# A change to a kernel

A Trainium2 kernel in raw Bass. Each change is traced through the code before it is run; then its result is given, and at the end why.

## The inputs

From the reference program:

~~~python
D_MODEL = 1024
BATCH = 1
SEQ = 512
DEPTH = 2
CHUNK = 64
NORM_EPS = 1e-6
FFN_HALF = 0.5
D_FF = 2816
A_HEAD_DIM = 64
A_WIDTH = D_MODEL // 2
A_HEADS = A_WIDTH // A_HEAD_DIM
W_LORA = 64
A_LORA = 64
G_LORA = 128
GN_EPS = 64e-5
A_PROJ = 3 * A_WIDTH + W_LORA + A_LORA + G_LORA
A_SPLITS = (A_WIDTH, 2 * A_WIDTH, 3 * A_WIDTH, 3 * A_WIDTH + W_LORA,
            3 * A_WIDTH + W_LORA + A_LORA)
B_WIDTH = D_MODEL // 2
B_BLOCKS = 8
B_BLOCK_DIM = B_WIDTH // B_BLOCKS
CONV_WIDTH = 4
LRU_C = 8.0
IN_PROJ = A_PROJ + 2 * B_WIDTH
C_HEAD_DIM = 64
C_HEADS = D_MODEL // C_HEAD_DIM
C_WIDTH = C_HEADS * C_HEAD_DIM
Q_BLOCK = 128
HEAD_DIM = 64
A_GROUPS = 4
A_WIDTH_2 = A_GROUPS * HEAD_DIM
A_CHUNK = 128
B_HEADS = 4
B_WIDTH_2 = B_HEADS * HEAD_DIM
RET_CHUNK = 128
ROPE_BASE = 10000.0
C_HEADS_2 = 8
C_KV_HEADS = 2
C_WIDTH_2 = C_HEADS_2 * HEAD_DIM
C_KV_WIDTH = C_KV_HEADS * HEAD_DIM
CMP_BLOCK = 32
CMP_STRIDE = 16
SEL_BLOCK = 64
N_SEL = 8
WINDOW = 512
CONV_WIDTH_2 = 3
def setup_inputs(seed=0):
    out = dict(first_inputs(seed))
    for name, value in second_inputs(seed + 1).items():
        if name != "x":
            out[name + "_2"] = value
    return out
def setup_inputs(seed=0):
    import zlib
    import numpy as np
    out = dict(_drawn_inputs(seed))
    spreads = {}
    factors = {'l0_k_k': 3.532, 'l0_gate_a_b': 8.0, 'l0_gate_x_b': 8.0}
    for name, (base, spread) in spreads.items():
        noise = np.random.default_rng([zlib.crc32(name.encode()), seed]).standard_normal(out[name].shape)
        drawn = base * np.exp(spread * noise) if base else spread * noise
        out[name] = __import__('jax').numpy.asarray(drawn.astype(out[name].dtype))
    for name, factor in factors.items():
        out[name] = (out[name] * factor).astype(out[name].dtype)
    return out
~~~

## The kernel

This version passes the check below. Parts that the changes do not touch are left out, as marked.

~~~python
import numpy as np
import concourse.bass as bass
from concourse import mybir
from contextlib import ExitStack
F32 = mybir.dt.float32
F32R = mybir.dt.float32r
BF16 = mybir.dt.bfloat16
ALU = mybir.AluOpType
ACT = mybir.ActivationFunctionType
AX = mybir.AxisListType.X
T = 512
D = 1024
DFF = 2816
NF = 22
CH = 8
# ... lines 16 to 18 left out
N_ADA = 96
ALPHA = 4.0 ** 0.25
def param_columns():
    cols = []
# ... lines 23 to 32 left out
    at, out = 0, {}
# ... lines 34 to 37 left out
PC, NPC = param_columns()
# ... lines 39 to 89 left out
    at, where, arr = 0, {}, []
# ... lines 91 to 97 left out
FFN1, MIX0, FFN2, FFN3, MIX1, FFN4, HYB0, CONV0, HYB1, CONV1 = range(10)
# ... lines 99 to 108 left out
    def did(self, *events):
        self.count += 1
        for event in events:
            self.table[event] = (self.handle.name, self.count)
        return self.handle
# ... lines 114 to 116 left out
    def wait_ge(self, *events):
        for event in events:
            if not self.table:
                continue
            name, count = self.table[event]
            if self.passed.get(name, 0) < count:
                self.passed[name] = count
                self.engine.wait_ge(self.handles[name], count)
class Ring:
    def __init__(self, buffers):
        self.buffers, self.ended, self.held = buffers, [()] * len(buffers), set()
        self.all, self.at, self.where, self.former = tuple(range(len(buffers))), {}, {}, {}
    def plan(self, name, *ended, hold=False, group=None):
        group = group or self.all
        at = self.at.get(group, 0)
# ... lines 132 to 134 left out
        self.at[group] = at + 1
# ... lines 136 to 142 left out
    def before(self, *name):
        return self.former[name]
# ... lines 145 to 217 left out
GAINS = {FFN1: "l0_ffn1_pre_g", MIX0: "l0_mix_pre_g", FFN2: "l0_ffn2_pre_g", FFN3: "l1_ffn1_pre_g",
         MIX1: "l1_mix_pre_g", FFN4: "l1_ffn2_pre_g"}
LN_NEXT = {HYB0: ("ln1_g_20", "ln1_b_20", 0, 3), CONV0: ("ln2_g_20", "ln2_b_20", 1, 0),
# ... lines 221 to 227 stand in the diff
def pieces_by_halves(s):
    return 14 if s in ROOT_MEAN_SQUARE and CHUNKS_OUT[s] == 22 else 16
CHUNKS_OUT = [22, 8, 22, 22, 8, 22, 8, 22, 8, 22]
HYB_TILES = [4, 2, 5, 3, 12, 13, 0, 1, 6, 7, 8, 9, 10, 11, 14, 15]
# ... lines 232 to 244 left out
def build(nc, a, order, known):
    ctx = ExitStack()
    with ctx:
# ... lines 248 to 252 left out
        def signal(name):
            return Signal(semaphore(name), table)
        cur = [16512]
        def place(name, cols, dt=F32, at=None):
            if at is None:
# ... lines 258 to 264 stand in the diff
        MXA, _ = place("MXA", 8 * T, at=sph_at)
        MXB, _ = place("MXB", 8 * T, at=spl_at)
        HH, h_at = place("HH", 8 * T, F32R)
        HL, _ = place("HL", 8 * T, F32R)
        Yh, _ = place("Yh", 8 * T, at=h_at)
        AH, a_at = place("AH", NF * T, F32R)
        AL, al_at = place("AL", NF * T, F32R)
# ... lines 272 to 277 stand in the diff
        ADA, _ = place("ADA", 1024)
        PCT, _ = place("PCT", NPC)
        CST, _ = place("CST", 3 * 128)
        MOD, _ = place("MOD", 96)
        SML, _ = place("SML", 48)
        SEL, _ = place("SEL", 32)
        ADS, _ = place("ADS", 32)
        LNM, _ = place("LNM", 48)
        Ya, _ = place("Ya", 8 * T, at=a_at)
        YLa, _ = place("YLa", 4 * T, at=h_at)
        YLb, _ = place("YLb", 4 * T, at=h_at + 8 * T * 4)
        LBS, _ = place("LBS", 4 * T, at=h_at + 12 * T * 4)
# ... lines 290 to 292 left out
        pe_done, act_done = signal("s_tensor_done"), signal("s_scalar_done")
        dve_done, pool_done = signal("s_vector_done"), signal("s_gpsimd_done")
        hi_ready, lo_ready = signal("s_weight_hi_ready"), signal("s_weight_lo_ready")
# ... lines 296 to 301 stand in the diff
            sig.count += 16
            table[event] = (sig.handle.name, sig.count)
            return sig.handle
# ... lines 305 to 307 left out
            return a["cst"][:, o:o + sum(cplace[n][1] for n in names)]
        def hp(k, lo=0, hi=T):
            return HH[:, k * T + lo:k * T + hi], HL[:, k * T + lo:k * T + hi]
# ... lines 311 to 317 stand in the diff
            return AH[:, m * T:(m + 1) * T]
        def al(m):
            return AL[:, m * T:(m + 1) * T]
# ... lines 321 to 364 left out
        STAGES = [((3, 0), (2, 128)), ((1, 0),), ((0, 0),)]
        WIDTH, AT_SP = [384, 384, 512], [0, 384, 768]
        def hyb_places(s):
# ... lines 368 to 372 left out
            H.update(C1=C1, PERM=C1[:, 0:128], CAUS=C1[:, 128:256], COS=C1[:, 256:768], SIN=C1[:, 768:1280],
# ... lines 374 to 381 left out
                     wsv=H["ws"].rearrange("p (g t) -> p g t", g=4),
                     PTC=[RS[:], ACC[:]], PP=[WK[:, w1 + 2560 * i:w1 + 2560 * i + 2560] for i in range(2)],
                     PT=WK[:, w1 + 5120:w1 + 7680], ST=[SCRX[:, 16 * i:16 * i + 16] for i in range(2)],
                     CA=MASK2[:, 0:128], IR=MASK2[:, 128:256])
# ... lines 386 to 392 stand in the diff
            return BASE[s] + CHUNKS[s] - 1 + min(AHEAD + -((7 - m) * CHUNKS_OUT[s] // 8) - 1, AHEAD - 1)
        def out_of(s):
            return Yh if s in NAMES or s in (CONV0, CONV1) else Y0 if s == MIX0 else Y1 if s == MIX1 else Ya
        def mixed(k):
            return (ah(4 + k), ah(k)) if k < 4 else hp(k)
# ... lines 398 to 403 left out
        ps = Ring([b for b in banks])
# ... lines 405 to 635 left out
            else:
                plan_conv(s)
        def tensor_program(e):
# ... lines 639 to 645 stand in the diff
                    for q in range(4):
                        mm = e.matmul(ps["adamm", b][32 * q:32 * q + 32, 0:8], SEL[:], ADS[:, q:32:4], start=True,
                                      stop=True, skip_group_check=True)
                    mm.then_inc(pe_done.did(("adamm", b)))
            def blocks(name, k0, c0, n=1):
                c, p = tile[0] // CH, tile[0] % CH
                if p == 0:
                    begin_chunk(c)
                for i in range(n):
                    order.append((name, k0, c0 + 128 * i))
                tile[0] += n
                o = (c % NSPL) * 1024 + p * 128
                used = [("used", c)] if tile[0] % CH == 0 else []
                return SPH[:, o:o + 128 * n], SPL[:, o:o + 128 * n], used
# ... lines 660 to 666 left out
            def first_by_halves(s, wname, cols):
                H0, H1 = HALVES
                held, freed = [], []
                def high(k, i, cs):
                    hh, b = hp(k)[0], ps["proj", s, i]
# ... lines 672 to 695 left out
                for k in range(AHEAD_TILES_LN):
                    w.wait_ge(("hh", s, k))
                    for i in range(EARLY_TILES_LN):
                        high(k, i, H1)
                    w.wait_ge(("hl", s, k))
                    for i in range(EARLY_TILES_LN):
                        low(k, i, H1)
                for k in range(AHEAD_TILES_LN):
                    for i in range(EARLY_TILES_LN, 6):
                        high(k, i, slice(0, T))
                        mm = low(k, i, slice(0, T))
# ... lines 707 to 712 stand in the diff
                    whole, held = AHEAD_TILES, []
                    for k in range(whole):
                        hh, hl = hp(k)
                        cs, tiles = HALVES[0], []
                        w.wait_ge(("hhh", s, k))
                        for i in range(6):
                            if k == 0:
                                w.wait_ge(*ps.before("proj", s, i))
                            wh, wl, used = blocks(wname, k * 128, cols[i])
                            tiles.append((wh, wl, used))
                            b = ps["proj", s, i][:, cs]
                            e.matmul(b, wh, hh[:, cs], start=k == 0, stop=False, skip_group_check=True)
# ... lines 725 to 732 left out
                    for k, tiles in enumerate(held):
                        hh, hl = hp(k)
                        cs = HALVES[1]
                        w.wait_ge(("hh", s, k))
                        for i, (wh, wl, used) in enumerate(tiles):
                            b = ps["proj", s, i][:, cs]
                            e.matmul(b, wh, hh[:, cs], start=False, stop=False, skip_group_check=True)
                            e.matmul(b, wl, hh[:, cs], start=False, stop=False, skip_group_check=True)
                        w.wait_ge(("hl", s, k))
                        for i, (wh, wl, used) in enumerate(tiles):
                            mm = e.matmul(ps["proj", s, i][:, cs], wh, hl[:, cs], start=False, stop=False,
                                          skip_group_check=True)
                            if used:
                                mm.then_inc(pe_done.did(*used))
# ... lines 747 to 752 stand in the diff
                    hh, hl = hp(k)
                    halves = []
                    w.wait_ge(("hh", s, k))
                    for i in range(6):
                        if k == 0:
                            w.wait_ge(*ps.before("proj", s, i))
                        wh, wl, used = blocks(wname, k * 128, cols[i])
                        halves.append((wh, wl, used))
                        e.matmul(ps["proj", s, i][:], wh, hh, start=k == 0, stop=False, skip_group_check=True)
                        e.matmul(ps["proj", s, i][:], wl, hh, start=False, stop=False, skip_group_check=True)
                    w.wait_ge(("hl", s, k))
# ... lines 764 to 772 left out
            def project_tokens(s, grp, n, wname, c0, at6=None):
                for k in range(8):
# ... lines 775 to 777 left out
                    for c in range(4):
                        if k == 0:
                            w.wait_ge(*ps.before("vp", s, grp, c))
                        hh, hl = hp(k, 128 * c, 128 * c + 128)
# ... lines 782 to 788 left out
            def sum_of_squares(s):
                w.wait_ge(("xacc", s, 7), ("boot_pool",), ("cst",), *ps.before("xsum", s))
                e.matmul(ps["xsum", s][:], MEANM, ACC[:], start=True, stop=True).then_inc(pe_done.did(("xsum", s)))
# ... lines 792 to 809 left out
            def project_out(s, wname, kt, pairs, ready, begin=0, end=None):
                tail, order_, split = [], list(out_order(kt, EARLY_OUT.get(s))), by_halves(s)
                tail_at = len(order_) - pieces_by_halves(s)
                for n, (m, k, first, last) in list(enumerate(order_))[begin:end]:
# ... lines 814 to 829 left out
                    if k == 0 and m == 5 and s >= HYB0:
                        w.wait_ge(("yacc", s, 3), *ps.before("yhalf", s))
                        e.matmul(ps["yhalf", s][:], MEANM, ACC[:], start=True, stop=True).then_inc(
# ... lines 833 to 854 left out
            def last_of_sum(s, half):
# ... lines 856 to 860 left out
                e.matmul(b, MEANM, ACC[:, cs], start=False, stop=True).then_inc(
# ... lines 862 to 869 left out
            def ffn(s):
                n = NAMES[s]
                cols = [c0 + m * 128 for m in range(NF) for c0 in (0, DFF)]
# ... lines 873 to 878 left out
            def conv(s):
                l = (s - CONV0) // 2
                cols = [c0 + m * 128 for m in range(NF) for c0 in (0, DFF)]
# ... lines 882 to 885 left out
            def mix0(s):
                cols = [128 * m for m in MIX0_TILES]
                R, K, V, LO, GLO = [0, 1, 2, 3], [4, 5, 6, 7], [8, 9, 10, 11], 12, 13
# ... lines 889 to 1127 left out
            def mix1(s):
                cols = [128 * m for m in range(16)]
# ... lines 1130 to 1142 left out
                def scores(n):
                    m, tiles = n // 3, STAGES[n % 3]
# ... lines 1145 to 1183 left out
                def values(n):
                    m, tiles = n // 3, STAGES[n % 3]
# ... lines 1186 to 1207 left out
            def hyb(s):
                l = (s - HYB0) // 2
                wn = f"w_in_2{l}"
                cols = [128 * m for m in HYB_TILES]
# ... lines 1212 to 1384 left out
        def scalar_program(e):
            w = Waits(e, handles, known)
            halved = [0]
            def halve_to(c):
                while halved[0] <= min(c, a["chunks"] - 1):
                    n = halved[0]
                    w.wait_ge(("raw", item_of(n)), *([("used", n - NSPL)] if n >= NSPL else []))
                    q, r = n % NSPL * 1024, item_of(n) % NRAW * 1024
                    e.activation(SPH[:, q:q + 1024], RAW[:, r:r + 1024], ACT.Copy).then_inc(hi_ready.did(("hi", n)))
                    halved[0] += 1
            def ln_exp_table():
                e.preload_act_table_set("natural_log_exp_and_others")
            def rsqrt_of(src, out, eps, scale, first, second, load=True):
                if load:
                    ln_exp_table()
                e.activation(out, src, ACT.Ln, bias=eps, scale=scale).then_inc(act_done.did(first))
                w.wait_ge(first)
                e.activation(out, out, ACT.Exp, scale=-0.5).then_inc(act_done.did(second))
            def rsqrt_of_x(s, *free):
                w.wait_ge(("xsum", s), *free)
                rsqrt_of(ps["xsum", s][:], RS[:], EPS6, 1.0, ("xln", s), ("rs", s), s == 0)
            def square_of_half(s, m, half):
                cs = HALVES[half]
                w.wait_ge(("out", s, m) if half else ("outh", s, m), *scr.before("yq", s, m))
                e.activation(scr["yq", s, m][:, cs], (ps["out", s, m] if half else ps["outh", s, m])[:, cs],
                             ACT.Square).then_inc(act_done.did(("ysq", s, m) if half else ("ysqh", s, m)))
# ... lines 1411 to 1425 left out
            def squares_of_x(s, k):
                if s not in GAINS:
                    return
                if k == 0:
                    w.wait_ge(("ysum", s - 1), ("x", s, 0))
                    e.activation(ACC[:], xt(0), ACT.Square).then_inc(act_done.did(("xsq", s, 0)))
                else:
                    w.wait_ge(("x", s, k), *scr.before("xq", s, k))
                    e.activation(scr["xq", s, k], xt(k), ACT.Square).then_inc(act_done.did(("xsq", s, k)))
            def norm_by_halves(s, *free):
                split, n = by_halves(s), s + 1
                for m in range(8):
# ... lines 1438 to 1442 left out
                    elif m == 0:
                        w.wait_ge(("out", s, 0), ("xsum", s), *([("rcolp",)] if s == MIX1 else []))
                        e.activation(ACC[:], ps["out", s, 0][:], ACT.Square).then_inc(act_done.did(("ysq", s, 0)))
                    else:
                        w.wait_ge(("out", s, m), *scr.before("yq", s, m))
                        e.activation(scr["yq", s, m], ps["out", s, m][:], ACT.Square).then_inc(
# ... lines 1449 to 1465 left out
                for k in range(AHEAD_TILES, 8):
                    next_tile(n, k, ("out", s, 7))
                    if k == 2 or k % 2:
                        halve_to(BASE[n] + 3 + k // 2 - (k == 2))
            def next_tile(s, k, free):
                if s > a["last"]:
                    return
                hi, lo = hp(k)
# ... lines 1474 to 1480 stand in the diff
                    else:
                        w.wait_ge(*scr.before("xq", s, k))
                        e.activation(scr["xq", s, k], xt(k), ACT.Square).then_inc(act_done.did(("xsq", s, k)))
                elif k:
                    w.wait_ge(("hx", s, k), free)
                    e.activation(hi, scr["hx", s, k], ACT.Copy).then_inc(act_done.did(("hh", s, k)))
            def x_of_norm(s, k):
                gname, bname = (f"ln{1 + s % 2}_{g}_2{(s - HYB0) // 2}" for g in "gb")
                w.wait_ge(("ysc", s, k))
                e.activation(xt(k), out_of(s)[:, k * T:(k + 1) * T], ACT.Identity, scale=pc(gname, k),
# ... lines 1491 to 1500 left out
            def ffn(s):
# ... lines 1502 to 1504 left out
                for m in range(NF):
                    halve_to(ahead_of(s, 2 * m + 1))
                    w.wait_ge(("gate", s, m))
                    e.activation(scr["g", s, m], scr["g", s, m], ACT.Silu).then_inc(act_done.did(("silu", s, m)))
# ... lines 1509 to 1511 left out
            def mix0(s):
# ... lines 1513 to 1515 left out
                K, V, LO, GLO, AA, KK = [4, 5, 6, 7], [8, 9, 10, 11], 12, 13, [14, 15, 16, 17], [18, 19, 20, 21]
# ... lines 1517 to 1523 left out
                def prep(j, q):
                    if q == 0:
                        w.wait_ge(("pw0", 1 + j), *([("bonmm", j - 2)] if j >= 2 else ()))
                        e.activation(KQ[j % 2], wk(K[j]), ACT.Square, scale=pc("l0_k_k", j)).then_inc(
                            act_done.did(("kq", j)))
                        w.wait_ge(("sz", j), ("halved_b",))
                        e.activation(LW[j], ps["sz", j][:], ACT.Tanh, scale=0.5, bias=pc("l0_w0", j)).then_inc(
                            act_done.did(("lw_t", j)))
                        w.wait_ge(("sa", j))
                        e.activation(wk(AA[j]), ps["sa", j][:], ACT.Tanh, scale=0.5, bias=pc("l0_a0", j)).then_inc(
                            act_done.did(("aa_t", j)))
                        e.activation(wk(KK[j]), wk(K[j]), ACT.Copy, scale=pc("l0_k_k", j)).then_inc(
                            act_done.did(("kk0", j)))
                        w.wait_ge(("lw_t", j))
                        e.activation(LW[j], LW[j], ACT.Identity, scale=DECAY, bias=DECAY).then_inc(
                            act_done.did(("lw1", j)))
                    elif q == 1:
# ... lines 1541 to 1544 left out
                        e.activation(KQ[j % 2], KQ[j % 2], ACT.Exp, scale=-0.5).then_inc(
# ... lines 1546 to 1548 left out
                    elif q == 2:
# ... lines 1550 to 1555 left out
                        e.activation(scr["cw", j], scr["cw", j], ACT.Exp, scale=-1.0).then_inc(
                            act_done.did(("enx", j)))
                for i in range(22):
                    halve_to(min(ahead_of(s, i), BASE[s] + 21))
                    m = MIX0_TILES[i]
                    if i < 14:
                        w.wait_ge(("pe0", i), ("om",), *ah_free(s))
                        e.activation(wk(m), scr["pc0", i], ACT.Copy, scale=om[:, m:m + 1]).then_inc(
# ... lines 1564 to 1567 left out
                    elif i == 14:
                        w.wait_ge(("pw0", 13))
                        e.activation(wk(GLO), wk(GLO), ACT.Tanh, scale=0.5).then_inc(act_done.did(("glo_t",)))
# ... lines 1571 to 1575 left out
                def lru(what, j):
# ... lines 1577 to 1581 left out
                    elif what == "tanh":
                        w.wait_ge(("gates", j), ("halved_b",), *([("h_", j - 2)] if j >= 2 else []))
                        g, ab, xb = [ps["gates", j, h] for h in range(2)], pc("l0_gate_a_b", j), pc("l0_gate_x_b", j)
                        lo, hi = slice(0, 64), slice(64, 128)
                        e.activation(L["A"][lo], g[0][lo], ACT.Tanh, scale=0.5, bias=ab[lo])
                        e.activation(L["A"][hi], g[1][hi], ACT.Tanh, scale=0.5, bias=ab[hi]).then_inc(
                            act_done.did(("gta", j)))
                        e.activation(L["M2"][lo], g[0][hi], ACT.Tanh, scale=0.5, bias=xb[hi])
                        e.activation(L["M2"][hi], g[1][lo], ACT.Tanh, scale=0.5, bias=xb[lo]).then_inc(
                            act_done.did(("gtx", j)))
                    elif what == "p2":
                        w.wait_ge(("lam8",), ("iu", j), ("gta", j))
                        e.activation(L["M2"], L["A"], ACT.Tanh, scale=s2[:, j:j + 1], bias=s2[:, j:j + 1]).then_inc(
# ... lines 1595 to 1685 left out
            def mix1(s):
# ... lines 1687 to 1724 left out
                for half in range(2):
# ... lines 1726 to 1728 left out
                    for c in range(4):
                        w.wait_ge(("vp", s, half, c), ("rcol",), *ah_free(s))
                        e.activation(wk(16 + 2 * c, 2)[:, 512 * half:512 * half + 512], ps["vp", s, half, c][:], ACT.Copy,
                                     scale=rcol[:, c:c + 1]).then_inc(act_done.did(("v", half, c)))
# ... lines 1733 to 1744 left out
            def norm_with_mean(s, l, o, *free):
# ... lines 1746 to 1769 left out
                def ahead(k, half):
                    if Y is Yh:
                        x_of_half(s, k, half)
                    if half and 6 in split:
                        cs, at = HALVES[1], 16 * (s - HYB0)
                        w.wait_ge(("ysc", s, k), ("mods",), *scr.before("hx", n, k))
                        e.activation(scr["hx", n, k][:, cs], Y[:, k * T:(k + 1) * T][:, cs], ACT.Identity,
                                     scale=LNM[:, at + k:at + k + 1], bias=LNM[:, at + 8 + k:at + 9 + k]).then_inc(
# ... lines 1778 to 1869 left out
            def hyb(s):
# ... lines 1871 to 1879 left out
                def pieces(at):
                    for what, *x in sorted(HYB_PIECES.get(at, ()), key=lambda piece: piece[0] == "cs"):
# ... lines 1882 to 1891 left out
                        elif what == "sgmean":
                            for hf in range(2):
                                q = scr["sgq", s, hf].rearrange("p (c g d) -> p c g d", c=2, g=4)
                                w.wait_ge(("sgc", s), *scr.before("sgq", s, hf))
                                e.activation(q, H["VA"][:, 2 * hf:2 * hf + 2], ACT.Square).then_inc(
                                    act_done.did(("sgsq", s, hf)))
                        elif what == "rety":
# ... lines 1899 to 1901 left out
                            if j == 0:
                                ln_exp_table()
                                w.wait_ge(("sgr", s, 1))
                                e.activation(H["VV"], H["VV"], ACT.Ln, bias=EPS5, scale=1.0 / 64).then_inc(
                                    act_done.did(("sgln", s)))
                                w.wait_ge(("sgln", s))
                                e.activation(H["VV"], H["VV"], ACT.Exp, scale=-0.5).then_inc(act_done.did(("sgrs", s)))
                        elif what == "gmean":
                            j = x[0]
                            w.wait_ge(("gy", s, j), *scr.before("gq", s, j))
                            e.activation(scr["gq", s, j], wk(QB[j]), ACT.Square).then_inc(act_done.did(("gq", s, j)))
# ... lines 1913 to 1970 left out
                e.activation(H["GT"].rearrange("p (c x) -> p c x", c=4), gsrc, ACT.Tanh, scale=0.5).then_inc(
                    act_done.did(("gtt", s)))
                scores(0, 2)
                for m in range(8):
# ... lines 1975 to 1991 left out
                    if 1 <= m <= 4:
                        k = m - 1
                        w.wait_ge(("vp", s, 1, 3), ("sgo", s, k) if k < 2 else ("gnl0", s, k - 2))
                        e.activation(hp(k)[0], wk((U + QB)[k]), ACT.Copy).then_inc(act_done.did(("out_hi", s, k)))
                    if m % 2:
                        r = m // 2
# ... lines 1998 to 2009 stand in the diff
                stages[s](s)
        def vector_program(e):
            w = Waits(e, handles, known)
            halved = [0]
# ... lines 2014 to 2018 left out
            def ada(i):
                b, k = i // 8, i % 8
                c = pc("c_2", k)
                r = item_of_ada(i) % NRAW * 1024
                raw = RAW[:, r:r + 1024]
                w.wait_ge(("raw", item_of_ada(i)))
                if k == 0:
                    if b == 6:
                        mods(5)
                    w.wait_ge(("cond",))
                    e.tensor_scalar(ADA[:], raw, c, None, ALU.mult).then_inc(dve_done.did(("ada", i)))
                else:
                    w.wait_ge(("ada", i - 1))
                    e.scalar_tensor_tensor(ADA[:], raw, c, ADA[:], ALU.mult, ALU.add).then_inc(
# ... lines 2033 to 2037 left out
                if k == 7:
                    w.wait_ge(("ada", i))
                    e.transpose(raw, ADA[:]).then_inc(dve_done.did(("adat", b)))
                    w.wait_ge(("adat", b), *([("adamm", b - 1)] if b else []))
                    e.tensor_reduce(ADS[:], raw.rearrange("p (b c) -> p b c", c=32), AX, ALU.add).then_inc(
                        dve_done.did(("adas", b)))
            def halve_to(c):
                while halved[0] <= min(c, a["chunks"] - 1):
                    n = halved[0]
                    if n % 2 == 0 and 0 < n <= 2 * N_ADA:
                        ada(n // 2 - 1)
                    if n > 16 and n <= 2 * N_ADA + 4 and n // 16 != 6 and n % 16 == (2 if n // 16 in (4, 10) else 4):
                        mods(n // 16 - 1)
                    w.wait_ge(("hi", n))
                    q, r = n % NSPL * 1024, item_of(n) % NRAW * 1024
                    e.tensor_tensor(SPL[:, q:q + 1024], RAW[:, r:r + 1024], SPH[:, q:q + 1024].bitcast(F32),
                                    ALU.subtract).then_inc(lo_ready.did(("lo", n)))
                    halved[0] += 1
            def add_square(s, k):
                if s <= a["last"] and s in GAINS and k:
                    w.wait_ge(("xsq", s, k), *([("xacc", s, k - 1)] if k > 1 else []))
                    e.tensor_tensor(ACC[:], ACC[:], scr["xq", s, k], ALU.add).then_inc(dve_done.did(("xacc", s, k)))
            def next_tile(s, k, after_hx=None):
                if s > a["last"]:
                    return
# ... lines 2063 to 2069 stand in the diff
                    if s == HYB0 and k:
                        w.wait_ge(("x", s, k), ("mods",), *scr.before("hx", s, k))
                        x, g, b = xt(k), modc(0, 1, k), modc(0, 0, k)
                    elif k:
                        at = 16 * (s - 1 - HYB0)
                        w.wait_ge(("ysc", s - 1, k), ("mods",), *scr.before("hx", s, k))
                        x = (Yh if s == HYB1 else Ya)[:, k * T:(k + 1) * T]
                        g, b = LNM[:, at + k:at + k + 1], LNM[:, at + 8 + k:at + 9 + k]
                    if k:
                        e.tensor_scalar(t, x, g, b, ALU.mult, ALU.add).then_inc(dve_done.did(("hx", s, k)))
                    if after_hx:
                        after_hx()
                    w.wait_ge(("hh", s, k))
                    e.tensor_tensor(lo, t, hi.bitcast(F32), ALU.subtract).then_inc(dve_done.did(("hl", s, k)))
# ... lines 2084 to 2089 left out
            def copies_of_out(s, *free):
                Y = out_of(s)
                for m in range(8):
# ... lines 2093 to 2097 left out
                    if m:
                        w.wait_ge(*([("yacc", s, m - 1)] if m > 1 else []))
                        e.tensor_tensor(ACC[:], ACC[:], scr["yq", s, m], ALU.add).then_inc(
                            dve_done.did(("yacc", s, m)))
                    e.tensor_copy(Y[:, m * T:(m + 1) * T], ps["out", s, m][:]).then_inc(dve_done.did(("y", s, m)))
            def postnorm(s, gname):
                Y, n = out_of(s), s + 1
                def scale(k):
# ... lines 2106 to 2120 left out
                def low_of_half(k, half):
# ... lines 2122 to 2124 left out
                    w.wait_ge(("hh", n, k) if half else ("hhh", n, k))
# ... lines 2126 to 2130 left out
                    x.then_inc(dve_done.did(("hl", n, k) if half else ("hlh", n, k)))
# ... lines 2132 to 2155 left out
            def ffn(s):
                for m in range(NF):
# ... lines 2158 to 2161 left out
                    e.tensor_tensor(g, ps["proj", s, 2 * m][:], RS[:], ALU.mult).then_inc(
                        dve_done.did(("gate", s, m)))
                    w.wait_ge(("proj", s, 2 * m + 1), *scr.before("u", s, m))
                    e.tensor_tensor(u, ps["proj", s, 2 * m + 1][:], RS[:], ALU.mult).then_inc(
                        dve_done.did(("up", s, m)))
# ... lines 2167 to 2171 left out
                    e.tensor_tensor(al(m), g, ah(m).bitcast(F32), ALU.subtract).then_inc(dve_done.did(("al", s, m)))
                copies_of_out(s, ("proj", s, 2 * NF - 1))
                postnorm(s, NAMES[s] + "_post_g")
            def mix0(s):
# ... lines 2176 to 2178 left out
                R, K, V, LO, GLO = [0, 1, 2, 3], [4, 5, 6, 7], [8, 9, 10, 11], 12, 13
# ... lines 2180 to 2251 left out
                        e.tensor_tensor(wk((XB + GB)[i - 14]), ps["proj", s, i][:], RS[:], ALU.mult).then_inc(
                            dve_done.did(("pe0", i)))
# ... lines 2254 to 2272 left out
                def lru(what, j):
# ... lines 2274 to 2300 left out
                    else:
                        hi, lo = hp(4 + j)
# ... lines 2303 to 2305 left out
                S, MX, LV = rwkv["S"], rwkv["MX"], rwkv["LV"]
# ... lines 2307 to 2396 left out
            def mix1(s):
# ... lines 2398 to 2400 left out
                    e.scalar_tensor_tensor(wk(i), ps["proj", s, i][:], 0.125 if i < 8 else 1.0, RS[:], ALU.mult,
                                           ALU.mult).then_inc(dve_done.did(("qk", i)))
# ... lines 2403 to 2417 left out
                def parts(n):
                    st = n % 3
                    if st == 2:
                        for h in range(2):
                            hi, lo = stick["HI"][h], stick["LO"][h]
# ... lines 2423 to 2465 left out
            def norm_with_mean(s, l, o):
# ... lines 2467 to 2651 left out
                def scale(k):
# ... lines 2653 to 2684 left out
            def hyb(s):
# ... lines 2686 to 2695 left out
                    e.tensor_copy(wk(HYB_TILES[i]), ps["proj", s, i][:]).then_inc(
                        dve_done.did(("pj", s, HYB_TILES[i])))
                def blocks(kv, src):
                    w.wait_ge(("sm2", s), ("pj", s, src), *([("cmp", s, "k")] if kv == "v" else []))
                    for hf in range(2):
                        pos = H["pos" + kv][:, 16 * hf:16 * hf + 16].rearrange("p (i o) -> p i o",
                                                                             o=1).broadcast_to([128, 16, 31])
                        x = wk(src)[:, 16 * hf:16 * hf + 496].rearrange("p (j i) -> p i j", i=16)
                        b = e.tensor_tensor(H["Gv"][:, 16 * hf:16 * hf + 16, :], x, pos, ALU.add)
                    b.then_inc(dve_done.did(("cblk", s, kv)))
# ... lines 2706 to 2747 left out
                            e.tensor_tensor(P3, ps["cs", s, g][:].rearrange("p (r x) -> p r x", r=4), b4(H["CMPN"]),
                                            ALU.add).then_inc(dve_done.did(("cmask", s, g)))
# ... lines 2750 to 2867 left out
                def low_parts(m):
                    if 1 <= m <= 4:
                        k = m - 1
                        hi, lo = hp(k)
                        w.wait_ge(("out_hi", s, k), ("sgo", s, k) if k < 2 else ("gnl0", s, k - 2))
                        e.tensor_tensor(lo, wk((U + QB)[k]), hi.bitcast(F32), ALU.subtract).then_inc(
                            dve_done.did(("out_lo", s, k)))
                    if m % 2:
                        r = m // 2
                        hi, lo = hp(4 + r)
                        w.wait_ge(("nsh", s, r))
                        e.tensor_tensor(lo, ps["so", s, r][:], hi.bitcast(F32), ALU.subtract).then_inc(
# ... lines 2880 to 2912 left out
            def mods_ready():
# ... lines 2914 to 2922 left out
                n.then_inc(dve_done.did(("lnm0",)))
                w.wait_ge(("lnm0",))
                for s, (g, b, l, o) in LN_NEXT.items():
# ... lines 2926 to 2942 stand in the diff
                if s == FFN4:
                    w.wait_ge(("mod", 11))
                    mods_ready()
                stages[s](s)
        def gpsimd_program(e):
# ... lines 2948 to 2950 left out
            m.then_inc(pool_done.did(("boot_pool",)))
            def mix0(s):
                RM, S = rwkv["RM"], rwkv["S"]
                w.wait_ge(("xsum", s))
# ... lines 2955 to 2959 left out
                first = rwkv["LV"][:, 320:352]
# ... lines 2961 to 3011 left out
        def sync_program(e):
            w = Waits(e, handles, known)
            items = [0]
            def load_to(j):
                while items[0] <= j:
                    i = items[0]
                    is_ada = i % 3 == 2 and i // 3 < N_ADA
                    n = i // 3 if is_ada else i - min((i + 1) // 3, N_ADA)
                    items[0] += 1
                    if not is_ada and n >= a["chunks"]:
                        continue
                    if i >= NRAW:
                        f = i - NRAW
                        if f % 3 == 2 and f // 3 < N_ADA:
                            w.wait_ge(("adas", f // 24) if f // 3 % 8 == 7 else ("ada", f // 3))
# ... lines 3027 to 3041 stand in the diff
                    ahead(s)
                    w.wait_ge(*ah_free(s))
                    e.dma_start(wk(41, 3), a["sm1"]).then_inc(landing(table_landed, ("sm1",)), 16)
                    w.wait_ge(("sm1",))
                    e.dma_start(rwkv["LV"], consts(["incl", "strict", "block", "first", "join2", "join4", "join8", "join16", "diag"])).then_inc(
                        landing(table_landed, ("lv",)), 16)
                elif s == MIX1:
                    ahead(s)
                    w.wait_ge(*ah_free(s), ("lv",))
                    e.dma_start(wk(24)[:, 0:384], consts(["suffix", "ones", "later"])).then_inc(
                        landing(table_landed, ("sufl",)), 16)
# ... lines 3053 to 3068 left out
            for half, cs in enumerate(HALVES):
                for k in range(8):
                    w.wait_ge(("x", a["last"] + 1, k) if half else ("xh", a["last"] + 1, k))
                    e.dma_start(a["out"][:, k * T:(k + 1) * T][:, cs], xt(k)[:, cs]).then_inc(
# ... lines 3073 to 3082 left out
def blocks_of(inputs, order):
    n = len(order) // CH
    ws = np.zeros((n, 128, CH, 128), np.float32)
# ... lines 3086 to 3111 left out
def columns(v):
    v = np.asarray(v).reshape(-1)
    return v.reshape(-1, 128).T
def small_arrays(inputs):
    pc = np.zeros((128, NPC), np.float32)
# ... lines 3117 to 3135 left out
    for l in range(2):
# ... lines 3137 to 3144 left out
        for n, w2, pos, w1 in (("k", "c_w2_k_2", "c_pos_k_2", "c_w1_k_2"), ("v", "c_w2_v_2", "c_pos_v_2", "c_w1_v_2")):
            for h in (0, 64):
                at("w2" + n)[h:h + 64] = inputs[w2][l]
                at("pos" + n)[h:h + 64] = np.asarray(inputs[pos][l]).T
                at("w1" + n)[h:h + 64] = (np.asarray(inputs[w1][l]).reshape(32, 64, 64).transpose(1, 0, 2)
                                          .reshape(64, 2048))
    return pc, sm1, sm2
def ada_pieces(inputs):
    w = np.asarray(inputs["w_ada_2"])
    return w.reshape(2, 8, 128, 6, 1024).transpose(0, 3, 1, 2, 4).reshape(96, 128, 1024)
def make(nc, order, known):
    def dram(name, shape, kind="ExternalInput"):
# ... lines 3157 to 3163 stand in the diff
        "out": dram("out_0", (128, 8 * T), "ExternalOutput"), "chunks": chunks, "last": LAST,
    }
    return build(nc, a, order, known)
def kernel(**inputs):
# ... lines 3168 to 3170 left out
    order = []
    nc = _bacc.Bacc("TRN2", target_bir_lowering=False, num_devices=1)
    assert make(nc, order, known) == known
# ... lines 3174 to 3180 stand in the diff
    r = _run(nc, [arrays], core_ids=[0])
    o = r.results[0]["out_0"].reshape(128, 8, T).transpose(2, 1, 0).reshape(1, T, D)
    return np.ascontiguousarray(o)
LAST = 9
~~~

## The check

Each version is built for the chip and then run in the instruction-level simulator with its race detector on. The run must end, and the outputs must be finite and agree with the reference within bounds. A version can fail by a data race, a semaphore race, a deadlock, NaN or inf, wrong values, a read of memory that it has not written, or a refusal by the build. The simulator fills memory that was never written with NaN and refuses most reads of bytes that still belong to an earlier tile.

## Change 1, to the kernel above

~~~diff
--- before.py
+++ after.py
@@ -221,7 +221,8 @@
            HYB1: ("ln1_g_21", "ln1_b_21", 1, 3)}
 ROOT_MEAN_SQUARE = (FFN1, MIX0, FFN2, FFN3, MIX1, FFN4)
 HALVES = (slice(0, 256), slice(256, 512))
-LAST_BY_VECTOR = (1, 4, 7)
+WARM_PRODUCTS = 12
+LAST_BY_VECTOR = (2, 6)
 AHEAD_TILES, AHEAD_TILES_LN, EARLY_TILES_LN = 2, 3, 5
 def by_halves(s):
     return (6, 7) if CHUNKS_OUT[s] == 8 else (7,)
@@ -258,7 +259,7 @@
                 at = cur[0]
                 cur[0] += -(-cols * 4 // 32) * 32
             return nc.alloc_sbuf_tensor_at(name, [128, cols], dt, offset=at), at
-        X, _ = place("X", 8 * T)
+        X, _ = place("X", 8 + 8 * T)
         RAW, _ = place("RAW", NRAW * CH * 128)
         SPH, sph_at = place("SPH", NSPL * CH * 128, F32R)
         SPL, spl_at = place("SPL", NSPL * CH * 128, F32R)
@@ -272,6 +273,7 @@
         MASK1, _ = place("MASK1", 256, BF16, at=al_at + 3 * T * 4)
         MASK2, _ = place("MASK2", 256, BF16, at=al_at + 19 * T * 4)
         WK, _ = place("WK", 2 * NF * T, at=a_at)
+        WARM, _ = place("WARM", 640, BF16, at=a_at)
         SCR, _ = place("SCR", 5 * T)
         ACC, _ = place("ACC", T)
         RS, _ = place("RS", T)
@@ -296,6 +298,7 @@
         raw_landed = [signal(f"s_raw{i}_landed") for i in range(NRAW)]
         x_landed = [signal(f"s_x{i}_landed") for i in range(8)]
         pc_landed, cst_landed = signal("s_params_landed"), signal("s_consts_landed")
+        begin_landed = signal("s_first_weights_landed")
         table_landed = signal("s_tables_landed")
         out_landed = signal("s_out_landed")
         def landing(sig, event):
@@ -311,7 +314,9 @@
         def pc(name, i=0, n=1):
             return PCT[:, PC[name] + i:PC[name] + i + n]
         def xt(k):
-            return X[:, k * T:(k + 1) * T]
+            return X[:, 8 + k * T:8 + (k + 1) * T]
+        def gain(s, k):
+            return X[:, k:k + 1] if s == FFN1 else pc(GAINS[s], k)
         def wk(u, n=1):
             return WK[:, u * T:(u + n) * T]
         def ah(m):
@@ -386,7 +391,7 @@
             return H
         def ahead_of(s, i):
             return BASE[s] + max(8, i + AHEAD)
-        boot_halves = [0, 0, 1, 2, 2, 3, 4, 5]
+        boot_halves = [0, 1, 1, 2, 2, 3, 4, 5]
         def ahead_of_out(s, m):
             if s in EARLY_OUT:
                 return BASE[s] + CHUNKS[s] - 8 + (5, 6, 6, 7, 7, 8, 9, 10)[m]
@@ -639,7 +644,8 @@
             w = Waits(e, handles, known)
             tile = [0]
             def begin_chunk(c):
-                w.wait_ge(("lo", c))
+                if c:
+                    w.wait_ge(("lo", c))
                 if c in SUMS_AT:
                     b = SUMS_AT[c]
                     w.wait_ge(("adas", b), ("sel",), *ps.before("adamm", b))
@@ -707,6 +713,23 @@
                     for tile_ in held[k]:
                         freed += tile_[2]
                 mm.then_inc(pe_done.did(*freed))
+            def first_tile_of_program(wname, cols):
+                hh, hl = hp(0)
+                w.wait_ge(("warm",))
+                for i in range(WARM_PRODUCTS):
+                    e.matmul(ps["xsum", FFN1][:], WARM[:, 0:128], WARM[:, 128:640], start=True, stop=True)
+                held = [blocks(wname, 0, cols[i]) for i in range(6)]
+                for tiles, hi, lo in ((range(4), ("hi0",), ("lo0",)), (range(4, 6), ("hi", 0), ("lo", 0))):
+                    w.wait_ge(hi, ("hh", FFN1, 0))
+                    for i in tiles:
+                        w.wait_ge(*ps.before("proj", FFN1, i))
+                        e.matmul(ps["proj", FFN1, i][:], held[i][0], hh, start=True, stop=False, skip_group_check=True)
+                    w.wait_ge(lo)
+                    for i in tiles:
+                        e.matmul(ps["proj", FFN1, i][:], held[i][1], hh, start=False, stop=False, skip_group_check=True)
+                    w.wait_ge(("hl", FFN1, 0))
+                    for i in tiles:
+                        e.matmul(ps["proj", FFN1, i][:], held[i][0], hl, start=False, stop=False, skip_group_check=True)
             def project_first(s, wname, cols):
                 whole = 0
                 if s - 1 in ROOT_MEAN_SQUARE:
@@ -747,6 +770,9 @@
                 elif s:
                     whole = AHEAD_TILES_LN
                     first_by_halves(s, wname, cols)
+                if s == FFN1:
+                    whole = 1
+                    first_tile_of_program(wname, cols)
                 for k in range(whole, 8):
                     if s == FFN1 and k == 6:
                         sum_of_squares(s)
@@ -1474,7 +1500,7 @@
                 if s in GAINS:
                     if k or s == 0:
                         w.wait_ge(("x", s, k), free)
-                        e.activation(hi, xt(k), ACT.Copy, scale=pc(GAINS[s], k)).then_inc(act_done.did(("hh", s, k)))
+                        e.activation(hi, xt(k), ACT.Copy, scale=gain(s, k)).then_inc(act_done.did(("hh", s, k)))
                     if k == 0:
                         w.wait_ge(*([("ysum", s - 1)] if s else []))
                         e.activation(ACC[:], xt(0), ACT.Square).then_inc(act_done.did(("xsq", s, 0)))
@@ -1998,12 +2024,22 @@
                         w.wait_ge(("cval", s, r))
                         e.activation(hp(4 + r)[0], ps["so", s, r][:], ACT.Copy).then_inc(act_done.did(("nsh", s, r)))
                 norm_with_mean(s, l, 2, *hyb_done(s))
-            w.wait_ge(("pc",), ("boot_pool",))
-            cs = pc("c_2", 0, 8)
-            e.activation(cs, cs, ACT.Silu).then_inc(act_done.did(("cond",)))
-            for k in range(8):
+            e.dma_start(RAW[:, 0:512], a["ws"][0][:, 0:512]).then_inc(landing(begin_landed, ("raw0",)), 16)
+            e.preload_act_table_set("silu_and_others")
+            w.wait_ge(("raw0",))
+            e.activation(SPH[:, 0:512], RAW[:, 0:512], ACT.Copy).then_inc(hi_ready.did(("hi0",)))
+            w.wait_ge(("raw", 0))
+            e.activation(SPH[:, 512:1024], RAW[:, 512:1024], ACT.Copy).then_inc(hi_ready.did(("hi", 0)))
+            halved[0] = 1
+            w.wait_ge(("x", 0, 0))
+            e.activation(ACC[:], xt(0), ACT.Square).then_inc(act_done.did(("xsq", FFN1, 0)))
+            for k in range(1, 8):
                 next_tile(FFN1, k, ("boot_pool",))
                 halve_to(boot_halves[k])
+                if k == 2:
+                    cs = pc("c_2", 0, 8)
+                    w.wait_ge(("pc",))
+                    e.activation(cs, cs, ACT.Silu).then_inc(act_done.did(("cond",)))
             w.wait_ge(("cst",))
             stages = [ffn, mix0, ffn, ffn, mix1, ffn, hyb, conv, hyb, conv]
             for s in range(a["last"] + 1):
@@ -2063,7 +2099,7 @@
                 hi, lo = hp(k)
                 if s in GAINS:
                     w.wait_ge(("hh", s, k))
-                    e.scalar_tensor_tensor(lo, xt(k), pc(GAINS[s], k), hi.bitcast(F32), ALU.mult,
+                    e.scalar_tensor_tensor(lo, xt(k), gain(s, k), hi.bitcast(F32), ALU.mult,
                                            ALU.subtract).then_inc(dve_done.did(("hl", s, k)))
                 else:
                     t = scr["hx", s, k]
@@ -2926,17 +2962,28 @@
                     at = 16 * (s - HYB0) + 8
                     m = e.tensor_tensor(LNM[:, at:at + 8], LNM[:, at:at + 8], modc(l, o, 0, 8), ALU.add)
                 m.then_inc(dve_done.did(("mods",)))
+            e.memset(WARM[:], 0.0).then_inc(dve_done.did(("warm",)))
+            w.wait_ge(("x", 0, 0))
+            e.tensor_scalar(hp(0)[0], xt(0), gain(FFN1, 0), None, ALU.mult).then_inc(dve_done.did(("hh", FFN1, 0)))
+            w.wait_ge(("hi0",))
+            e.tensor_tensor(SPL[:, 0:512], RAW[:, 0:512], SPH[:, 0:512].bitcast(F32), ALU.subtract).then_inc(
+                lo_ready.did(("lo0",)))
+            next_tile(FFN1, 0)
+            w.wait_ge(("hi", 0))
+            e.tensor_tensor(SPL[:, 512:1024], RAW[:, 512:1024], SPH[:, 512:1024].bitcast(F32), ALU.subtract).then_inc(
+                lo_ready.did(("lo", 0)))
+            halved[0] = 1
+            for k in range(1, 8):
+                next_tile(FFN1, k)
+                if k > 1:
+                    add_square(FFN1, k - 1)
+                halve_to(boot_halves[k])
+            add_square(FFN1, 7)
             w.wait_ge(("pc",), ("boot_pool",))
             for n in NAMES.values():
                 g = pc(n + "_post_g", 0, 8)
                 h = e.tensor_scalar(g, g, 0.5, None, ALU.mult)
             h.then_inc(dve_done.did(("halved_g",)))
-            for k in range(8):
-                next_tile(FFN1, k)
-                if k > 1:
-                    add_square(FFN1, k - 1)
-                halve_to(boot_halves[k])
-            add_square(FFN1, 7)
             w.wait_ge(("cst",), ("halved_g",))
             stages = [ffn, mix0, ffn, ffn, mix1, ffn, hyb, conv, hyb, conv]
             for s in range(a["last"] + 1):
@@ -3027,15 +3074,19 @@
                         else:
                             w.wait_ge(("lo", f - min((f + 1) // 3, N_ADA)))
                     r = i % NRAW
-                    e.dma_start(RAW[:, r * 1024:(r + 1) * 1024], a["wa"][n] if is_ada else a["ws"][n]).then_inc(
+                    first = 0 if i else 512
+                    e.dma_start(RAW[:, r * 1024 + first:(r + 1) * 1024],
+                                a["wa"][n] if is_ada else a["ws"][n][:, first:1024]).then_inc(
                         landing(raw_landed[r], ("raw", i)), 16)
             def ahead(s):
                 load_to(item_of(BASE[s] + AHEAD) + NRAW - 1)
-            e.dma_start(PCT[:], a["pc"]).then_inc(landing(pc_landed, ("pc",)), 16)
             for k in range(8):
-                e.dma_start(xt(k), a["x"][:, k * T:(k + 1) * T]).then_inc(landing(x_landed[k], ("x", 0, k)), 16)
+                e.dma_start(xt(k) if k else X[:, 0:8 + T], a["x"][:, k * T + 8 * (k > 0):(k + 1) * T + 8]).then_inc(
+                    landing(x_landed[k], ("x", 0, k)), 16)
                 if k < 3:
                     load_to(k)
+                if k == 2:
+                    e.dma_start(PCT[:], a["pc"]).then_inc(landing(pc_landed, ("pc",)), 16)
             e.dma_start(CST[:], consts(["ident", "mean", "bd"])).then_inc(landing(cst_landed, ("cst",)), 16)
             for s in range(a["last"] + 1):
                 if s == MIX0:
@@ -3157,7 +3208,7 @@
         return nc.dram_tensor(name, shape, F32, kind=kind).ap()
     chunks = sum(CHUNKS[:LAST + 1])
     a = {
-        "x": dram("in_x", (128, 8 * T)), "pc": dram("in_pc", (128, NPC)),
+        "x": dram("in_x", (128, 8 + 8 * T)), "pc": dram("in_pc", (128, NPC)),
         "cst": dram("in_cst", constants()[1].shape), "sm1": dram("in_sm1", (128, NSM1)),
         "sm2": dram("in_sm2", (2, 128, NSM2)), "wa": dram("in_wa", (96, 128, 1024)),
         "ws": dram("in_ws", (chunks, 128, CH * 128)),
@@ -3174,7 +3225,8 @@
     pc, sm1, sm2 = small_arrays(inputs)
     x = np.asarray(inputs["x"])[0]
     arrays = {
-        "in_x": np.ascontiguousarray(x.reshape(T, 8, 128).transpose(2, 1, 0).reshape(128, 8 * T)),
+        "in_x": np.concatenate([columns(inputs[GAINS[FFN1]]).astype(np.float32),
+                                x.reshape(T, 8, 128).transpose(2, 1, 0).reshape(128, 8 * T)], 1),
         "in_pc": pc, "in_cst": constants()[1], "in_sm1": sm1, "in_sm2": sm2,
         "in_wa": np.ascontiguousarray(ada_pieces(inputs)), "in_ws": blocks_of(inputs, order),
     }
~~~

### Trace

1. The hunks, in order.
- a. `WARM_PRODUCTS = 12`; `LAST_BY_VECTOR` becomes (2, 6).
- b. `X` grows by 8 columns.
- c. New `WARM`, bf16 [128, 640], at `a_at`, aliasing `AH`, `WK` and `Ya`.
- d. New semaphore `begin_landed`.
- e. `xt(k)` shifts by 8; `gain` reads `X[:, k:k+1]` for FFN1.
- f. `boot_halves[1]` becomes 1.
- g. `begin_chunk(0)` drops the wait on `("lo", 0)`.
- h. `first_tile_of_program`: 12 warm matmuls into `ps["xsum", FFN1]`, then 18 for k=0; `whole = 1`.
- i. ScalarE and VectorE `next_tile` use `gain`.
- j. ScalarE boot: own DMA of `RAW[:, 0:512]`, chunk 0 in halves, Silu moved to k=2.
- k. VectorE boot: memset of `WARM`, `hh` of tile 0, `lo0`, `lo 0`; halving of gains moved later.
- l. SyncE: item 0 loads columns 512:1024, tile 0 carries the gains, `PCT` loads after k=2.
- m. Host `in_x` gains 8 leading columns.

2. Layout of x. For k=0 the source is `0 : T+8`, 520 columns, onto `X[:, 0:8+T]`. For k=1 it is 520:1032 onto `xt(1)` = 520:1032. For k=7 it is 3592:4104, and the width is 8+4096 = 4104. `columns` of a 1024-vector gives [128, 8] with column k holding elements 128k to 128k+127, the same partition order as x tile k. SBUF grows by 32 bytes; the total cannot be formed from the printed lines.

3. Do gain reads follow their DMA? `X[:, 0:8]` lands with `("x", 0, 0)` on `x_landed[0]`. Of the x loads, ScalarE `next_tile(FFN1, k)` waits only on `("x", 0, k)`, a different semaphore, but `w.wait_ge(("x", 0, 0))` stands before the `ACC` square on the same queue. VectorE waits on `("x", 0, 0)` before its first `tensor_scalar`. Later writes go through `xt(k)`, which starts at column 8, so the gains survive.

4. Chunk 0 in RAW. Item 0: `first = 512`, r=0, destination `RAW[:, 512:1024]`, event `("raw", 0)` at 16 on `raw_landed[0]`. ScalarE's DMA fills `RAW[:, 0:512]`, same dtype, a plain copy, at 16 on its own semaphore. These two DMAs each have their own semaphore, in line with the advice of the Trainium skill, DMA: Bandwidth & Descriptors (one semaphore per in-flight slot). For ada items i is nonzero, so the destination stays 1024 wide. Refill of slot 0 waits on `("lo", 0)`, count 2 of `lo_ready`. That subtract is issued after `w.wait_ge(("hi", 0))`, count 2 of `hi_ready`, which covers both ScalarE reads of RAW, and `lo0` precedes it on VectorE's in-order queue.

5. VectorE reads. `lo0` reads `RAW[:, 0:512]` and `SPH[:, 0:512]` after `("hi0",)`, itself after `("raw0",)`. `next_tile(FFN1, 0)` waits on `("hh", 0, 0)`, now on `dve_done` at count 2 (`warm` is 1), so the same-engine read of `hi` carries a semaphore wait. Does VectorE write an F32R output legally? The `hl` write with `lo` in `HL` is an F32R output from VectorE's fp32 datapath, and the `tensor_scalar` output is an SBUF 4-byte operand at an aligned offset with pointer scalar and input both starting at partition 0.

6. Weights on TensorE. `blocks` for i=0..5 gives p=0..5, offsets 0, 128, …, 640. Tiles 0–3 span columns 0:512, gated by `hi0` and `lo0`. Tiles 4–5 span 512:768, gated by `("hi", 0)` and `("lo", 0)`. Then k=1, i=0,1 take p=6,7, columns 768:1024, with no `begin_chunk`; the wait on `("lo", 0)` has already passed on this queue. `tile[0]` reaches 8 at k=1, i=1, so `("used", 0)` is still posted by the general loop and none of the six held blocks carries a `used`. The order list is unchanged: k=0, cols 0..5.

7. Accumulation. Each `proj` bank gets `start=True` on its first matmul over the whole 512 columns, then two adds: wh·hh, wl·hh, wh·hl. The loop from k=1 uses `start=k == 0`, false. The sum matches the three products of the old loop.

8. Does the warm bank collide? The warm output is [128, 512] fp32, one bank, with bf16 operands both in partitions 0–127. If `xsum` shared a bank with a `proj` tile, the later `sum_of_squares` at k=6 would already clash in mid-accumulation, so they differ. Nothing earlier in the program uses PSUM. The real `xsum` matmul has `start=True` and follows the warm ones; the Trainium skill, PSUM — Partial Sum Buffer, states that matmuls start and complete in program order. ScalarE reads the bank only after `("xsum", 0)`.

9. `WARM` aliases `AH` bytes 0–1279 of `ah(0)`. Writer before first read: the memset covers all 640 columns under the name `WARM`, and TensorE waits on `("warm",)`. Is the later write of `ah(0)` ordered after the warm reads? It follows `silu`, `gate` and a `proj` completion event from a later matmul, so the in-order completion covers the warm matmuls. The `ah(m)` write itself is left out. It writes before anything reads under the name `AH`.

10. Removed waits. ScalarE loses the early `("pc",)` and `("boot_pool",)`. `boot_pool` returns at k=1 through `free`; `pc` returns at k=2 before the Silu, and no earlier ScalarE instruction touches `PCT`. The k=0 square writes `ACC` without `boot_pool`; the GpSimd boot lines are left out. The Square there has no bias operand printed. Table choice: `silu_and_others` is preloaded and the compiler places further loads; the Trainium skill does not say whether that set name exists.

11. VectorE loses `("pc",)` ahead of the loop. Does `halve_to` reach `PCT`? k=1 gives chunk 1, odd. k=3 gives chunk 2, which calls `ada(0)`: it reads `c_2` after `("cond",)`, posted after `("pc",)`. k=6 gives chunk 4, `ada(1)`, which waits on `("ada", 0)`. `mods` needs n > 16. `add_square(FFN1, 1)` waits on `("xsq", 0, 1)`, a later `act_done` count than `("xsq", 0, 0)`, so `ACC` is complete.

12. Deadlock? SyncE issues x0, item 0, x1, item 1, x2, item 2, `PCT`, x3–x7. Whether `load_to(2)` blocks depends on `NRAW`, left out; the order of these loads is unchanged. ScalarE `halve_to(1)` at k=1 needs item 1, already issued. `cond` needs only `pc`, and precedes ScalarE's `hi 2` at k=3. Chunks 3–5 in the boot need what they needed before: loads issued after `CST` and, where n >= `NSPL`, `("used", n - NSPL)`, which depends on `hh` and `hl` of k=1 or k=2, produced earlier on both queues. No cycle appears.

13. `LAST_BY_VECTOR`: its uses are left out, so no finding is drawn from it.

14. Weighing. No printed line gives an unordered access, an unwritten read or a cycle. The riskiest new access is the TensorE read of `WARM` over `AH`, closed by `w.wait_ge(("warm",))` before it and by the `proj` completion chain after it. Next is ScalarE's gain read, closed by `w.wait_ge(("x", 0, 0))`. The remaining risk lies in the table name and the left-out lines. The forecast is a pass.

Verdict before the run: it passes the check (chance of passing: 72 in 100).

### Result

The version passed the check. It also gave the right result on a Trainium2 chip.

## Why change 1 passed

A near version read memory that it had not written, or went out of bounds:

~~~text
RuntimeError: Attempt to read data for sbuf tensor X_50 (id: 7) accessed memory that's potentially conflicting with
  - GAIN1_X0_51 (line 261, 
~~~

From that version to this one:

~~~diff
--- before.py
+++ after.py
@@ -260,7 +260,5 @@
                 cur[0] += -(-cols * 4 // 32) * 32
             return nc.alloc_sbuf_tensor_at(name, [128, cols], dt, offset=at), at
-        GAIN1, g_at = place("GAIN1", 8)
-        X, _ = place("X", 8 * T)
-        GAIN1_X0, _ = place("GAIN1_X0", 8 + T, at=g_at)
+        X, _ = place("X", 8 + 8 * T)
         RAW, _ = place("RAW", NRAW * CH * 128)
         SPH, sph_at = place("SPH", NSPL * CH * 128, F32R)
@@ -317,7 +315,7 @@
             return PCT[:, PC[name] + i:PC[name] + i + n]
         def xt(k):
-            return X[:, k * T:(k + 1) * T]
+            return X[:, 8 + k * T:8 + (k + 1) * T]
         def gain(s, k):
-            return GAIN1[:, k:k + 1] if s == FFN1 else pc(GAINS[s], k)
+            return X[:, k:k + 1] if s == FFN1 else pc(GAINS[s], k)
         def wk(u, n=1):
             return WK[:, u * T:(u + n) * T]
@@ -3084,5 +3082,5 @@
                 load_to(item_of(BASE[s] + AHEAD) + NRAW - 1)
             for k in range(8):
-                e.dma_start(xt(k) if k else GAIN1_X0[:], a["x"][:, k * T + 8 * (k > 0):(k + 1) * T + 8]).then_inc(
+                e.dma_start(xt(k) if k else X[:, 0:8 + T], a["x"][:, k * T + 8 * (k > 0):(k + 1) * T + 8]).then_inc(
                     landing(x_landed[k], ("x", 0, k)), 16)
                 if k < 3:
~~~

The most fragile place is the first x load, which brings the FFN1 gains and tile 0 in one DMA of 8 + 512 = 520 columns. The message fits the rule of the check: most reads are refused when their bytes still belong to another tensor.

The near version wrote them through the alias `GAIN1_X0`, placed `at=g_at` over `GAIN1` and the first 512 columns of `X`. It then read tile 0 through `xt(0)` under the name `X`, which nothing had written. The message names that pair: a read of `X_50` conflicting with `GAIN1_X0_51`. The reader is not named; it is likely VectorE's `tensor_scalar(hp(0)[0], xt(0), gain(FFN1, 0), ...)` or ScalarE's square into `ACC`. The near version on a chip: not run.

This version keeps one tensor, `place("X", 8 + 8 * T)`. The DMA writes `X[:, 0:8 + T]`, `xt(k)` starts at column 8, and `gain` reads `X[:, k:k + 1]`, so writer and readers share a name. Both engines pass `w.wait_ge(("x", 0, 0))` before the first read.

`WARM` at `a_at` is also an alias, but `e.memset(WARM[:], 0.0)` writes all 640 columns under that name, and TensorE waits on `("warm",)`.

The trace in hindsight. Steps 2 and 3 decided it: 520 columns onto `X[:, 0:8+T]`, read under the same name after `("x", 0, 0)`. Step 14 ranked `WARM` above that access, yet the near version broke on the x load. Step 12 is right that chunks 3–5 need loads issued after `CST`, but it skips chunk 2: by `load_to` that is item 3, which also comes after x3–x7 and `CST`. Its "the order of these loads is unchanged" holds for the x tiles and the items but is false for `PCT`, which moved from first place to after item 2. Step 8 guessed distinct banks; steps 9, 10, 12 and 13 rested on left-out lines. The result settles the table name, the F32R output, the early `ACC` write, the 32 extra bytes and `LAST_BY_VECTOR`.

To carry over. When two loads are merged into one DMA over adjacent SBUF regions, check that the DMA's destination and every later read use the same tensor name, and that each reading engine waits on that DMA's semaphore or on an event posted after such a wait.
